# A change to a kernel

A Trainium2 kernel in raw Bass. Each change is traced through the code before it is run; then its result is given, and at the end why.

## The inputs

From the reference program:

~~~python
D_MODEL = 1024
BATCH = 1
SEQ = 512
DEPTH = 1
MLSTM_HEADS = 4
MLSTM_HEAD_DIM = D_MODEL // MLSTM_HEADS
MLSTM_WIDTH = MLSTM_HEADS * MLSTM_HEAD_DIM
MLSTM_CONV = 4
MLSTM_CHUNK = 128
ATTN_GROUPS = ((128, 1), (512, 4), (2048, 16))
ATTN_HEADS_PER_GROUP = 8
ATTN_HEAD_DIM = 64
ATTN_N_GROUPS = len(ATTN_GROUPS)
ATTN_HEADS = ATTN_N_GROUPS * ATTN_HEADS_PER_GROUP
ATTN_WIDTH = ATTN_HEADS * ATTN_HEAD_DIM
ATTN_OUT = ATTN_HEADS_PER_GROUP * ATTN_HEAD_DIM
ATTN_BLOCK = 128
N_BUCKETS = 32
MAX_DISTANCE = 2048
D_FF = -(-8 * D_MODEL // (3 * 256)) * 256
EPS = 1e-6
IN_SIZES = (MLSTM_WIDTH, MLSTM_WIDTH, MLSTM_WIDTH, 2 * MLSTM_HEADS, MLSTM_WIDTH,
            ATTN_WIDTH, ATTN_WIDTH, ATTN_WIDTH, 2 * D_MODEL)
IN_WIDTH = sum(IN_SIZES)
GLA_HEADS = 4
GLA_DK = 128
GLA_DV = 256
GLA_GATE_RANK = 16
GLA_TAU = 16.0
GLA_CHUNK = 64
NSA_HEADS = 8
NSA_GROUPS = 2
NSA_REP = NSA_HEADS // NSA_GROUPS
NSA_DH = 64
NSA_CMP_LEN = 32
NSA_CMP_STRIDE = 16
NSA_SLC_LEN = 64
def setup_inputs(seed=0):
    out = dict(first_inputs(seed))
    for name, value in second_inputs(seed + 1).items():
        if name != "x":
            out[name + "_2"] = value
    return out
def setup_inputs(seed=0):
    import zlib
    import numpy as np
    out = dict(_drawn_inputs(seed))
    spreads = {}
    factors = {'conv_b': 5.586, 'mlstm_norm_g': 4.632, 'nsa_cmp_pe_k_2': 29.98, 'norm_ffn_g': 3.435}
    for name, (base, spread) in spreads.items():
        noise = np.random.default_rng([zlib.crc32(name.encode()), seed]).standard_normal(out[name].shape)
        drawn = base * np.exp(spread * noise) if base else spread * noise
        out[name] = jnp.asarray(drawn.astype(out[name].dtype))
    for name, factor in factors.items():
        out[name] = (out[name] * factor).astype(out[name].dtype)
    return out
~~~

## The kernel

This version passes the check below. Parts that the changes do not touch are left out, as marked.

~~~python
import itertools
import numpy as np
import concourse.bass as bass
from concourse import mybir
from contextlib import ExitStack
D = 1024
S = 512
# ... lines 8 to 18 stand in the diff
WARM_START = 9
EPS = 1e-6
NEG = -1e30
COLS = {}
_at = 0
for _name, _n in [("mix_g", 8), ("conv_w", 64), ("conv_b", 16), ("mnorm", 8), ("ffn_g", 8), ("final_g", 8),
                  ("pre2", 8), ("post2", 8), ("fpre2", 8), ("fpost2", 8), ("balpha", 4), ("glag", 2),
                  ("bif", 2), ("eps", 1), ("one", 1), ("nhalf", 8), ("pek", 16), ("pev", 16)]:
    COLS[_name] = _at
    _at += _n
NCOL = _at
CON = {}
_at = 0
for _name, _n in [("ident", 128), ("mean", 1), ("big", 128), ("ba", 512), ("bc", 124),
                  ("m01", 124), ("glam", 128), ("unfold", 128), ("strip", 4),
                  ("residue", 4)]:
    CON[_name] = _at
    _at += _n
NCON = _at
GLA_FIRST = [("gv", 0), ("gv", 1), ("gr", 0), ("gr", 1), ("gq", 0), ("gk", 0), ("gv", 2)]
GLA_UNITS = [([("gv", 3), ("gq", 1)], [("gk", 1), ("gv", 4)]),
             ([("gv", 5), ("gq", 2), ("gr", 2)], [("gr", 3), ("gk", 2), ("gv", 6)]),
             ([("gv", 7), ("gq", 3), ("gr", 4)], [("gr", 5), ("gk", 3), ("kc", 0)]),
             ([("vc", 0), ("gr", 6), ("gr", 7)], [("nq", 0), ("nq", 1)],
              [("nq", 2), ("nq", 3), ("ks", 0), ("kw", 0), ("vs", 0), ("vw", 0)])]
def unit_order():
    u = []
    def add(name, j, k0=0, k=8):
        u.append((name, j, k0, k))
    def ffn(sfx):
        def down(a, b, js):
# ... lines 50 to 58 stand in the diff
                    for n in ("gate", "up"):
                        add(n + sfx, t)
                        add(n + sfx, t + 1)
                        for x in itertools.islice(behind, 1):
                            down(*x)
            for x in behind:
                down(*x)
            if sfx in PAIRED and b < 22:
                behind = iter([(a, b, (j,)) for j in range(8)])
            elif not sfx:
                down(a, b, range(8))
        if sfx:
            for x in range(6):
                add("last2", x, LAST_K)
    def head(h, between):
        own = [("qm", 0), ("qm", 1), ("km", 0), ("km", 1), ("vm", 0), ("vm", 1)]
        if h == 0:
            own = [own[x] for x in (0, 1, 4, 2, 3, 5)]
        for i, (n, j) in enumerate(own):
            add(n, 2 * h + j)
            if i in between:
                u.append(between[i])
    def pair(hp):
# ... lines 82 to 108 left out
        add("mg", j)
        add("pg", j)
    for j in range(8):
        add("mn", j)
    for j in range(8):
        add("pn", j, 0, 4)
    for j in range(8):
        add("out2", j)
    ffn("2")
    return u
BUSY_DVE = ("qm", "km", "vm", "om", "qa", "ka", "va", "gb", "nq", "kc", "vc", "ks", "vs",
            "kw", "vw", "mg", "pg", "mn", "pb", "pn")
UNITS = unit_order()
AT = {(n, j, k0): i for i, (n, j, k0, nk) in enumerate(UNITS)}
PARTS = {"qm": 2, "km": 2, "vm": 1, "om": 1, "va": 1, "ga": 1, "gb": 1, "pb": 1, "small2": 1, "gk": 2, "gv": 1,
         "gr": 1, "ks": 2, "kw": 2, "vs": 1, "vw": 1, "mg": 1, "mn": 1, "pn": 1}
TOKENS = ("vm", "va", "gk", "gv", "vs", "vw", "small2")
LS_ROWS = [0, 64, 96, 0]
SB = [2, 3, 4]
OB = 5
NSA_PARTS = [(0, (0, 1)), (3, (0,)), (3, (1,)), (2, (0,)), (2, (1,)), (1, (0, 1))]
def lo_on_pool(i):
# ... lines 131 to 143 stand in the diff
        p = pair_start(i)
        if UNITS[i][0] in ("if", "small2"):
            before[i, None] = []
            continue
        if UNITS[i][0] == "last2" and UNITS[i][1] < 4:
            before[i, None] = [("prod", unit_of("up2", 20), 6)]
            continue
        if p is None:
            h += h % 2
            chunks = [((i, None), (h, h + 1), ("unit", i))]
        elif p == i:
            chunks = [((i, c), (h + c,), ("prod", i, c)) for c in range(7)]
        else:
            continue
        for key, at, reader in chunks:
            at = [x % (2 * NW) for x in at]
            slot[key] = at[0]
            before[key] = [x for x in dict.fromkeys(holder[y] for y in at) if x]
            for x in at:
                holder[x] = reader
            h += len(at)
    return slot, before
def place_raw():
    order, user, slot, before = list(range(NR)), {}, {}, {}
    for i, (name, j, k0, nk) in enumerate(UNITS):
        if name in ("if", "small2"):
            continue
        x = order.pop(0)
# ... lines 172 to 193 left out
    def wait_ge(self, sem, value):
        if sem is not None and self.passed.get(id(sem), 0) < value:
            self.passed[id(sem)] = value
            self.eng.wait_ge(sem, value)
# ... lines 198 to 200 left out
class Order:
    def __init__(self):
        self.ring, self.taken, self.turn = [0, 1, 2, 3], 0, 0
        self.holder, self.bank, self.before, self.later = {}, {}, {}, []
# ... lines 205 to 214 left out
    def none(self, *a):
        pass
    hi_products = lo_products = none
    activate = start = load = split = products = evict = after = fold = spread = mean = norm_root = none
    conv_in = conv_on = ones = gates_1 = gates_log = gates_scan = gates_2 = bias_vector = store_vectors = gate_columns = none
    load_max = add_diagonal = scores = weights = numerators = normed = gated = split_ya = none
    enter_attention = load_bias = attention_scores = attention_softmax = attention_turn = attention_out = none
    choose_strips = unfold = shares = split_yb = enter_ffn = two_means = two_roots = enter_gla = log_sigmoids = log_sigmoids_log = log_sigmoids_end = none
    decay = decay_exp = final_norm = gla_scores = gla_updates = gla_states = gla_outs = gla_scaled = gla_gated = none
    split_yg = compress_load = compress_blocks = compress = compress_out = none
    enter_nsa = nsa_scores = nsa_softmax = nsa_scale = nsa_turn = nsa_out = none
    nsa_exp = few_exp = attention_exp = rest_yb = none
    few_scores = few_softmax = few_scale = few_turn = few_out = keep_yn = split_yn = rest_yn = none
    post_factor = post_norm = post_next = post_add = post_sum = behind_root = finish = none
    small_products = small_evict = small_select = keep_warm = gates_products = gates_evict = gates_select = none
    pair_products = pair_keep = pair_held = pair_add = pair_silu = pair_hi = pair_lo = none
    chunk_add = chunk_hi = chunk_lo = forms_x = forms = forms_hi = forms_lo = none
    enter_last = last_products = last_evict = last_fold = last_factor = last_norm = last_add = last_out = none
    x_tokens = o_tokens = tok_products = tok_square = tok_gain = tok_root = tok_final = tok_out = none
class Fill:
# ... lines 235 to 237 left out
    def step(self):
        e = self.e
        while self.work:
# ... lines 241 to 251 left out
            self.work.pop(0)
# ... lines 253 to 262 left out
    def drain(self, last=False):
# ... lines 264 to 271 left out
def decays_on(e):
    while e.steps:
        e.decay_exp(*e.steps.pop(0))
def flush(e, turns=True):
# ... lines 276 to 278 left out
    for what, i, part in now:
        if what == "unit":
# ... lines 281 to 287 left out
            if part < PARTS.get(name, 1):
# ... lines 289 to 307 left out
            e.split_yg(i)
        elif what == "final":
            e.final_norm(i)
            if i < 7:
                e.later.append(("final", i + 1, 1))
def flush_all(e):
    while e.later:
        flush(e)
def ahead(e, i):
    if i + 2 < len(UNITS):
        e.split(i + 2)
    settle(e)
    decays_on(e)
    if i + 5 < len(UNITS):
        e.load(i + 5)
def quarter(e, i, q):
    if q == 0:
        ahead(e, i)
        e.sum_bank("sum", i)
    e.products(i, range(2 * q, 2 * q + 2))
    if q % 2:
        flush(e, not e.turns_apart)
def evict(e, i):
# ... lines 331 to 337 stand in the diff
    ahead(e, i)
    e.sum_bank("sum", i)
    if nk == 6:
        e.products(i, range(6))
    else:
        e.products(i, range(nk // 2))
        flush(e, not e.turns_apart)
        e.products(i, range(nk // 2, nk))
    flush(e, not e.turns_apart)
    evict(e, i)
def lead(e, a, norm, last=True):
    b, c = a + 1, a + 2
    if norm == "n3":
        return lead_two(e, a)
    for q in range(4):
        if q == 0:
            ahead(e, a)
            e.sum_bank("sum", a)
        if q == 3:
            e.turn_bank("mean", norm)
            e.mean(norm)
        e.products(a, range(2 * q, 2 * q + 2))
        if q % 2:
# ... lines 361 to 522 left out
    at = 9
# ... lines 524 to 566 left out
    at, e.turns_apart = unit_of("qa", 1), True
# ... lines 568 to 623 left out
    for j in range(8):
        unit(e, unit_of("ga", j))
        unit(e, unit_of("pa", j))
    e.ring = [0, 1]
    ask(e, 0, 0)
    e.attention_softmax(0, 0)
    e.attention_exp(0, 0)
    attention_blocks(e)
    e.ring = [0, 1, 2, 3]
    for j in range(8):
        unit(e, unit_of("pb", j))
    flush_all(e)
    for j in range(8):
        unit(e, unit_of("out", j))
def ffn(e, sfx, norm):
    e.enter_ffn(sfx)
    at = unit_of("gate" + sfx)
    if norm == "n2":
        lead(e, at, norm)
        at += 3
    else:
        lead_post(e, at)
# ... lines 646 to 652 stand in the diff
    steps = []
    for i in range(at, end):
        nk, p = UNITS[i][3], pair_start(i)
        if p == i:
            steps += [("pair", i, c) for c in range(7)]
        elif p is None and nk == 6:
            steps.append(("unit", i, range(6)))
        elif p is None:
# ... lines 661 to 667 stand in the diff
        done[("prod", i, x) if kind == "pair" else ("unit", i)] = n
    beyond = len(UNITS) if sfx else end + 2
    chunks = [(i, c) for i in range(at + 2, beyond) for c in ([None] if pair_start(i) is None else
# ... lines 671 to 677 stand in the diff
            if x in (0, 1, 2, 6):
                e.sum_bank({0: "sum_z", 1: "sum", 2: "sum", 6: "sum_w"}[x], i + (x == 2))
            e.pair_products(sfx, i, x)
        else:
            if x[0] == 0:
                e.sum_bank("sum", i)
            e.products(i, x)
        now, queue = queue, []
        for what, i2, y in now:
            if what == "silu":
                e.pair_silu(i2, y)
            elif what == "hi":
                e.pair_hi(i2, y)
                queue.append(("lo", i2, y))
            else:
                e.pair_lo(i2, y)
        for y in pending:
            e.chunk_lo(*y)
        pending = []
        while n_hi < len(chunks) and all(done[y] < n for y in W_BEFORE[chunks[n_hi]]):
            while n_add < min(n_hi + 2, len(chunks)):
                e.chunk_add(*chunks[n_add])
                n_add += 1
            e.chunk_hi(*chunks[n_hi])
            pending.append(chunks[n_hi])
# ... lines 703 to 711 stand in the diff
                for y in pending:
                    e.chunk_lo(*y)
                pending = []
            if x[-1] == UNITS[i][3] - 1:
                evict(e, i)
        else:
            gate = UNITS[i][0][0] == "g"
            if x == 0:
                e.pair_keep(i)
            elif x == 4:
                e.pair_held(i)
            elif x > 4:
                e.pair_add(i, x - 5)
                queue.append(("silu" if gate else "hi", i, x - 5))
    for y in pending:
        e.chunk_lo(*y)
    for y in chunks[n_hi:]:
        e.chunk_hi(*y)
        e.chunk_lo(*y)
def last(e):
    e.enter_last()
    for j in range(8):
# ... lines 734 to 770 left out
    at = unit_of("small2")
# ... lines 772 to 808 left out
    last = GLA_UNITS[3][2]
# ... lines 810 to 840 left out
    at = unit_of("mg")
# ... lines 842 to 911 left out
def post(e, name):
# ... lines 913 to 915 left out
    ahead(e, unit_of("gate2"))
# ... lines 917 to 942 left out
def build(nc, xT_d, wst_d, con_d, col_d, relb_d, oh_d, wa2_d, w1_d, w2_d, out_d, scr_d, mx_d):
# ... lines 944 to 948 left out
    AX = mybir.AxisListType.X
    with ExitStack() as ctx:
# ... lines 951 to 954 left out
        HH = sb("HH", [128, 8, 512], r32)
        HL = sb("HL", [128, 8, 512], r32)
        AH = sb("AH", [128, 8, 512], r32)
        AL = sb("AL", [128, 8, 512], r32)
# ... lines 959 to 976 left out
        def at(*name):
            return reached[name] if counted else reached.get(name, (None, 0))
# ... lines 979 to 999 left out
        def f(ap):
            return ap.bitcast(f32)
# ... lines 1002 to 1020 left out
        def plain(which, j, n=512):
            at_ = H_at + 2048 * (8 * "HH HL AH AL".split().index(which) + j)
# ... lines 1023 to 1084 left out
        F1 = parts(14336 if "" in PAIRED else 3072, *[512] * 6)
        OT2 = part(0, 4096).rearrange("p (j t) -> p j t", j=8)
        F2 = parts(0 if "2" in PAIRED else 5632, *[512] * 6)
        TF = part(18432, 1792)
        TH = {sfx: rounded(a, 7168) for sfx, a in (("", 0), ("2", 4096))}
        TL = {sfx: rounded(a, 7168) for sfx, a in (("", 7168), ("2", 11264))}
        def weight(X, i, k):
            o = W_SLOT[i, None] * 512 + k * 128
            return X[:, o // 1024, o % 1024:o % 1024 + 128]
        def whole(X, i, n):
            name, j = UNITS[i][:2]
            if name == "last2" and j < 4:
                return (TH if X is WH else TL)["2"][:, 1024 * j:1024 * j + n]
            return X[:, W_SLOT[i, None] // 2, 0:n]
        def last_weight(X, k, o, n):
            return whole(X, unit_of("last2", 3 * (o // 512) + k // 2, LAST_K), 1024)[:, k % 2 * 512 + o % 512:
                                                                                     k % 2 * 512 + o % 512 + n]
        def chunk(X, i, c):
            h = W_SLOT[i, c]
            return X[:, h // 2, h % 2 * 512:h % 2 * 512 + 512]
        def raw(i):
            return RAW[:, R_SLOT[i], :]
        def raw_chunk(i, c):
            x, o = ((i, 0), (i, 512), (i + 1, 0), (i + 1, 512), (i, 0), (i, 512), (i + 1, 512))[c]
            return raw(x)[:, o:o + 512]
        GATE = parts(18432, 512, 512)
        KEPT, HELD, UP = part(19456, 512), part(19968, 256), VT[:, :]
# ... lines 1112 to 1119 stand in the diff
                "last": [plain("HH", n, LAST_S) for n in range(4)]}
        TMP = {"post2": parts(nsa_at + 8192, 512, 512, 512, 512)}
        SRC = {"post2": NM3}
        ON_DVE = {"post2": (0, 1)}
        LT = [plain("HL", n, LAST_S) for n in range(4)] + [plain("HH", n, LAST_S) for n in range(4, 8)]
        OG, SQT = [plain("HL", 4 + d) for d in (0, 1)], [plain("HL", 6 + d) for d in (0, 1)]
        XTK, GB = [plain("AL", 6 + d) for d in (0, 1)], [plain("AH", 6 + d) for d in (0, 1)]
        TS = GT[:, 0:8]
        R1 = VT[:, :]
        SGT = VT[:, :]
        GG = COL[:, COLS["pre2"]:COLS["pre2"] + 8]
        def moving(name, k0):
            if name in ("qm", "km", "vm", "if", "om", "qa", "ka", "va", "ga", "gb"):
                return HH, HL, "h1"
            if name in ("pa", "pb"):
                return AH, AL, {"pa": "ya", "pb": "yb"}[name]
            if name in ("out", "pg", "pn", "gate2", "up2"):
                return HH, HL, {"out": "mt", "pg": "yg", "pn": "yn", "gate2": "h4", "up2": "h4"}[name]
# ... lines 1138 to 1144 stand in the diff
                return AH, AL, "mt2"
            return AH, AL, "h3"
        def norm_of(name):
            return {"h1": "n1", "h2": "n2", "h3": "n3", "h4": "n5"}[moving(name, 0)[2]]
        def gate_tile(i):
            name, j, k0, nk = UNITS[i]
            if name == "om":
                return so[:, j % 2 * 512:j % 2 * 512 + 512]
            return {"ga": sgt, "gb": gb3[:, j, :], "mg": SGT, "mn": SN3[:, j, :]}[name]
        def ffn_tile(name, j, x):
            return (F2 if name[-1] == "2" else F1)[2 * x + j % 2]
        def by_residue(ap):
            return ap.rearrange("p (r u) -> p u r", r=4)
        def by_time(ap):
            return ap.rearrange("p (u r) -> p u r", r=4)
        def score_column(b):
            return 0 if b else 128
        def last_square(j):
            return SUMS["last"][1 + j % 3 if j else 0]
        def sums(name, n):
            if name == "n1":
                return SUMS[name][n]
            if name == "n5":
# ... lines 1168 to 1172 left out
        def unit_tokens(i):
            name, j, k0, nk = UNITS[i]
# ... lines 1175 to 1185 left out
        class Sync(Order):
# ... lines 1187 to 1198 left out
            def load(s, i):
                name, j, k0, nk = UNITS[i]
                if name == "small2":
                    sp.wait_ge(*at("prod", unit_of("up", 20), 6))
                    S.dma_start(WS, wst_d[i, :, 0:624]).then_inc(*small_in.next("small"))
                    return
                for key in R_BEFORE[i]:
                    sp.wait_ge(*at(*key))
                d = S.dma_start(raw(i)[:, 0:nk * 128], wst_d[i, :, 0:nk * 128])
                d.then_inc(*raw_in[R_SLOT[i]].next("raw", i))
            def store_vectors(s):
                sp.wait_ge(*at("free", "vector", 2))
                d = S.dma_start(scr_d.rearrange("g h i -> h g i"), vecs[0:24, :].rearrange("p (g i) -> p g i", g=3))
                d.then_inc(*vector_out.next("vectors"))
            def load_max(s, hs):
                sp.wait_ge(*at("max_out"))
                for h in hs:
                    if h == 2:
                        sp.wait_ge(*at("gate_m"))
                    elif h == 3:
                        sp.wait_ge(*at("columns_turned"))
                    row = bass.AP(mx_d.tensor, mx_d.offset + 512 * h, [[0, 128], [1, 512]])
                    S.dma_start(MX[h], row).then_inc(*max_in[h].next("max", h))
            def enter_attention(s):
                sp.wait_ge(*at("vectors"))
                sp.wait_ge(*at("summed", 3, 3))
            def load_bias(s, hp):
                if hp > 1:
                    sp.wait_ge(*at("free", "qk", hp - 2, 3, 0))
                for i in (0, 1):
                    for g, a, n in ((2, 0, 128), (1, 128, 128), (0, 256, 256)):
                        src = bass.AP(scr_d.tensor, scr_d.offset + (g * 32 + 2 * hp + i) * 384, [[1, 128], [1, n]])
                        d = S.dma_start(BI[hp % 2][:, 512 * i + a:512 * i + a + n], src)
                        d.then_inc(*bias_in[hp % 2].next("bias", hp, i, g))
            def attention_softmax(s, hp, b):
# ... lines 1234 to 1240 stand in the diff
            def compress_load(s):
                sp.wait_ge(*at("across", 3, 1))
                for c in (0, 1):
                    S.dma_start(W1[c], w1_d[c]).then_inc(*w1_in.next("w1", c))
            def enter_last(s):
                sp.wait_ge(*at("unit", unit_of("down2", 7, 0)))
                for d in (0, 1):
                    S.dma_start(GB[d], wst_d[len(UNITS), :, 512 * d:512 * d + 512]).then_inc(*gain_in.next("gain", d))
            def last_out(s, p):
                sp.wait_ge(*at("x", "last", 2 * p))
                sp.wait_ge(*at("x", "last", 2 * p + 1))
                o = out_d[:, 2 * LAST_S * p:2 * LAST_S * (p + 1)].rearrange("p (j t) -> p j t", j=2)
                S.dma_start(o, XT[:, 2 * p:2 * p + 2, 0:LAST_S]).then_inc(*out_done[0].next("out", p))
            def tok_out(s, d):
                if d == 0:
                    sp.wait_ge(*at("tok_final", d))
                    S.dma_start(out_d[:, 3072:3584], OG[d]).then_inc(*out_done[0].next("out", "tok", d))
            def finish(s):
                sp.wait_ge(*at("out", "tok", 0))
                sp.wait_ge(*at("out", "tok", 1))
        class Tensor(Order):
            def start(s):
# ... lines 1263 to 1272 left out
            def products(s, i, ks):
                name, j, k0, nk = UNITS[i]
                XH, XL, x = moving(name, k0)
                out = PS[:, s.bank["sum", i], :]
                for k in ks:
                    wh, wl = weight(WH, i, k), weight(WL, i, k)
                    if k == 0:
                        s.free("sum", i)
                        pe.wait_ge(*at("lo", i))
                    pe.wait_ge(*at(x, "lo", k))
                    T.matmul(out, wh, XH[:, k, :], start=k == 0, stop=False)
                    T.matmul(out, wh, XL[:, k, :], start=False, stop=False)
                    m = T.matmul(out, wl, XH[:, k, :], start=False, stop=k == nk - 1)
                    if k == nk - 1:
                        m.then_inc(*unit_sum.next("unit", i))
            def gates_products(s, r):
                b = s.bank["gates",]
                pe.wait_ge(*at("gates", "scaled"))
                for k in range(4 * r, 4 * r + 4):
                    pe.wait_ge(*at("x", (0, 1, 2, 2, 3, 3, 4, 4)[k]))
                    o = k % 4 * 32
                    t = T.matmul(PS[o:o + 32, b, :], WG[:, 32 * k:32 * k + 32], XT[:, k, :], start=r == 0, stop=r == 1)
                if r:
                    t.then_inc(*pe_done["mlstm"].next("gates", "sum"))
            def small_products(s, r):
                b = s.bank["small",]
                if r == 0:
# ... lines 1300 to 1306 stand in the diff
                    t.then_inc(*pe_done["gla"].next("small", "sum"))
            def small_select(s, i):
                s.free("sum", i)
                pe.wait_ge(*at("free", "small"))
                t = T.matmul(PS[0:112, s.bank["sum", i], :], WS[:, 512:624], small_sums, start=True, stop=True)
                t.then_inc(*unit_sum.next("unit", i))
            def gates_select(s):
                s.free("sum", 2)
                pe.wait_ge(*at("free", "gates"))
                t = T.matmul(PS[0:36, s.bank["sum", 2], :], WG[:, 256:292], gate_sums, start=True, stop=True)
                t.then_inc(*unit_sum.next("unit", 2))
            def hi_products(s, i, k):
                name, j, k0, nk = UNITS[i]
                XH, XL, x = moving(name, k0)
                out = PS[:, s.bank["sum", i], :]
                if k == 0:
                    s.free("sum", i)
                    pe.wait_ge(*at("lo", i))
                pe.wait_ge(*at(x, "hi", k))
                T.matmul(out, weight(WH, i, k), XH[:, k, :], start=k == 0, stop=False)
                T.matmul(out, weight(WL, i, k), XH[:, k, :], start=False, stop=False)
            def lo_products(s, i, k):
                name, j, k0, nk = UNITS[i]
                XH, XL, x = moving(name, k0)
                pe.wait_ge(*at(x, "lo", k))
                T.matmul(PS[:, s.bank["sum", i], :], weight(WH, i, k), XL[:, k, :], start=False, stop=False)
            def pair_products(s, sfx, i, c):
# ... lines 1334 to 1342 left out
                for m in range(4):
                    pe.wait_ge(*at("forms", "lo", sfx, m, 0))
                    pe.wait_ge(*at("forms", "lo", sfx, m, 1))
# ... lines 1346 to 1383 left out
            def last_products(s, j, ks):
                out = PS[:, s.bank["last", j], 0:LAST_S]
                s.free("last", j)
                for k in ks:
# ... lines 1388 to 1390 left out
                    T.matmul(out, wh, AH[:, k, 0:LAST_S], start=k == 0, stop=False)
                    T.matmul(out, wh, AL[:, k, 0:LAST_S], start=False, stop=False)
                    m = T.matmul(out, wl, AH[:, k, 0:LAST_S], start=False, stop=k == 5)
# ... lines 1394 to 1400 left out
            def o_tokens(s, d):
                b = s.bank["tok", d]
                s.free("tok", d)
                for n in range(4):
                    pe.wait_ge(*at("free", "sum", unit_of("down2", 4 * d + n, 8)))
                    T.matmul(PS[:, b, 128 * n:128 * n + 128], OT2[:, 4 * d + n, LAST_S:512], ident(), start=n == 0,
                             stop=False, is_transpose=True)
            def tok_products(s, d, ks):
                out = PS[:, s.bank["tok", d], :]
                for k in ks:
                    xh, xl = AH[:, k, LAST_S:512], AL[:, k, LAST_S:512]
# ... lines 1412 to 1687 left out
        class Scalar(Order):
            def start(s):
# ... lines 1690 to 1695 left out
                for js in ((0,), (1,), (2, 3), (4, 5, 6, 7)):
                    for j in js:
                        act.wait_ge(*at("x", (0, 1, 2, 2, 3, 3, 4, 4)[j]))
                        s.scaled_hi("h1", HH, j, XT[:, j, :], col("mix_g", j))
# ... lines 1700 to 1711 left out
            def scaled_hi(s, x, X, j, src, g):
                t = A.activation(X[:, j, :], src, ACT.Copy, scale=g)
# ... lines 1714 to 1736 left out
            def forms_hi(s, sfx, m):
                act.wait_ge(*at("forms", sfx, m))
                t = A.activation(TH[sfx][:, 1792 * m:1792 * m + 1792], TF, ACT.Copy, scale=1.0)
                t.then_inc(*act_done["ffn"].next("forms", "hi", sfx, m))
# ... lines 1741 to 1776 left out
                t = A.activation(RB, RB, ACT.Exp, scale=-0.5)
                t.then_inc(*act_done["norm"].next("free", "spread", "n3"))
            def activate(s, i):
                j = UNITS[i][1]
                act.wait_ge(*at("free", "sum", i))
                t = A.activation(th2, rr[:, j % 2 * 512:j % 2 * 512 + 512], ACT.Tanh, scale=0.5)
                t.then_inc(*act_done["attn"].next("tanh", i))
            def evict(s, i):
                name, j, k0, nk = UNITS[i]
                if name in ("om", "ga", "gb", "mg", "mn"):
                    act.wait_ge(*at("free", "sum", i))
                    x = gate_tile(i)
                    A.activation(x, x, ACT.Tanh, scale=0.5).then_inc(*act_done["attn"].next("tanh", i))
                elif name == "small2":
                    act.wait_ge(*at("free", "sum", i))
                    t = A.activation(gts[0:24, :], gts[0:24, :], ACT.Tanh, scale=0.5)
                    t.then_inc(*act_done["attn"].next("tanh", i))
                elif name == "out":
                    act.wait_ge(*at("free", "sum", i))
                    s.scaled_hi("h2", AH, j, XT[:, j, :], col("ffn_g", j))
                    s.square("n2", j, XT[:, j, :])
                elif name in ("gate", "gate2"):
                    act.wait_ge(*at("free", "sum", i))
# ... lines 1800 to 1806 stand in the diff
                elif name == "out2":
                    act.wait_ge(*at("unit", i))
                    if j < 7:
                        s.square("post2", j, PS[:, s.bank["sum", i], :])
                        return
                    act.wait_ge(*at("acc", "post2", 5))
                    for h in (0, 1):
                        t = A.activation(sums("post2", j)[:, 256 * h:256 * h + 256],
                                         PS[:, s.bank["sum", i], 256 * h:256 * h + 256], ACT.Square)
                        t.then_inc(*act_done["norm"].next(*(("sq", "post2", j) if h else ("sq", "post2", j, 0))))
            def after(s, i, p):
                name, j, k0, nk = UNITS[i]
                if name in ("qm", "km") and p == 1:
                    act.wait_ge(*at("conv", i, 3))
                    A.activation(th_, yc, ACT.Tanh, scale=0.5).then_inc(*act_done["mlstm"].next("tanh", i))
                elif name == "down":
                    act.wait_ge(*at("free", "sum", i))
                    s.scaled_hi("h3", AH, j, XT[:, j, :], GG[:, j:j + 1])
                    s.square("n3", j, XT[:, j, :])
                    s.square("n4", j, XT[:, j, :], col("final_g", j))
                elif name in ("ks", "kw") and p == 1:
                    act.wait_ge(*at("blocks", 1))
                    act.wait_ge(*at("free", "sum", i))
# ... lines 1830 to 1832 left out
                elif name in ("pb", "pn"):
                    x, X, src = ("mt", HH, MG3) if name == "pb" else ("mt2", AH, NM3)
                    act.wait_ge(*at("merged", i))
                    s.scaled_hi(x, X, j, src[:, j, :], 1.0)
# ... lines 1837 to 1877 left out
            def split_ya(s, h):
                for j in (0, 1):
                    act.wait_ge(*at("free", "hm", h, j))
                    t = A.activation(AH[:, 2 * h + j, :], ya[j], ACT.Copy, scale=1.0)
# ... lines 1882 to 1904 left out
            def rest_yb(s, hp):
                act.wait_ge(*at("yb", hp))
                t = A.activation(AH[:, hp, :], yb, ACT.Copy, scale=1.0)
# ... lines 1908 to 1923 left out
            def decay_exp(s, h, p):
# ... lines 1925 to 1929 left out
                elif p == 1:
                    act.wait_ge(*at("rest", h))
# ... lines 1932 to 1943 left out
            def split_yg(s, h):
                for j in (0, 1):
                    act.wait_ge(*at("free", "on", h, j))
                    t = A.activation(HH[:, 2 * h + j, :], yf[j], ACT.Copy, scale=1.0)
# ... lines 1948 to 1985 left out
            def split_yn(s, j):
                act.wait_ge(*at("free", "npv", j))
                act.wait_ge(*at("unit", unit_of("pg", 7)))
                t = A.activation(HH[:, j, :], NQ[j], ACT.Copy, scale=1.0)
                t.then_inc(*act_done["nsa"].next("yn", "hi", j))
            def post_next(s, name, j):
                if name == "post2":
                    act.wait_ge(*at("x", name, j))
                    s.scaled_hi("h4", HH, j, XT[:, j, :], col("fpre2", j))
# ... lines 1995 to 2014 left out
        class Vector(Order):
            def start(s):
# ... lines 2017 to 2021 left out
                for j in range(8):
# ... lines 2023 to 2028 left out
                    s.scaled_lo("h1", HH, HL, j, XT[:, j, :], col("mix_g", j))
# ... lines 2030 to 2090 left out
            def forms_x(s, sfx, m):
                g = "fpre2" if sfx else "ffn_g"
                dve.wait_ge(*at("free", "spread", "n5" if sfx else "n2"))
                if m:
                    dve.wait_ge(*at("forms", "lo", sfx, m - 1, 0))
                    dve.wait_ge(*at("forms", "lo", sfx, m - 1, 1))
# ... lines 2097 to 2102 left out
                t.then_inc(*dve_done["ffn"].next("forms", "x", sfx, m))
            def forms(s, sfx, m):
                T0, T1, T2, T3, T4, T5, T6 = (TF[:, 256 * n:256 * n + 256] for n in range(7))
                dve.wait_ge(*at("forms", "x", sfx, m))
                V.tensor_tensor(T1, T3, VT[:, 0:256], ALU.subtract)
                t = V.tensor_tensor(T4, VT[:, 0:256], T0, ALU.subtract)
                t.then_inc(*dve_done["ffn"].next("forms", "t1", sfx, m))
                dve.wait_ge(*at("forms", "t1", sfx, m))
                t = V.tensor_tensor(T5, T4, T3, ALU.subtract)
                t.then_inc(*dve_done["ffn"].next("forms", "t2", sfx, m))
                dve.wait_ge(*at("forms", "t2", sfx, m))
                t = V.tensor_tensor(T6, T2, T5, ALU.add)
                t.then_inc(*dve_done["ffn"].next("forms", sfx, m))
            def forms_lo(s, sfx, m):
                a = 1792 * m
                dve.wait_ge(*at("forms", "hi", sfx, m))
                t = V.tensor_tensor(TL[sfx][:, a:a + 1024], TF[:, 0:1024], f(TH[sfx][:, a:a + 1024]), ALU.subtract)
                t.then_inc(*dve_done["ffn"].next("forms", "lo", sfx, m, 0))
# ... lines 2121 to 2125 left out
            def pair_add(s, i, n):
# ... lines 2127 to 2131 left out
                    t = V.tensor_tensor(KEPT[:, 256:512], PS[:, s.bank["sum", i + 1], 256:512], HELD, ALU.add)
# ... lines 2133 to 2142 left out
                if name[0] == "u":
                    dve.wait_ge(*at("free", "sum", i + n))
                    dve.wait_ge(*at("silu", unit_of("gate" + name[2:], j)))
# ... lines 2146 to 2154 left out
            def two_means(s):
# ... lines 2156 to 2161 left out
                dve.wait_ge(*at("free", "sum", unit_of("up", 21)))
# ... lines 2163 to 2184 left out
            def evict(s, i):
                name, j, k0, nk = UNITS[i]
# ... lines 2187 to 2204 left out
                    scale, view = 0.125 if name == "qa" else None, by_time if j > 3 else None
                    s.scaled(i, by_residue(dst) if view else dst, 0, 128, scale, view).then_inc(*bank_read.next(*free))
                elif name in ("pa", "pg"):
                    gate = unit_of({"pa": "ga", "pg": "mg"}[name], j)
                    dve.wait_ge(*at("unit", i))
                    dve.wait_ge(*at("gate", gate))
                    t = V.tensor_tensor((MG3 if name == "pa" else NM3)[:, j, :], gate_tile(gate), src, ALU.mult)
                    t.then_inc(*bank_read.next(*free))
                elif name in ("pb", "pn"):
                    gate, M = (unit_of("gb", j), MG3) if name == "pb" else (unit_of("mn", j), NM3)
                    x = gate_tile(gate)
                    dve.wait_ge(*at("unit", i))
                    dve.wait_ge(*at("gate", gate))
                    V.tensor_tensor(x, x, src, ALU.mult).then_inc(*bank_read.next(*free))
                    dve.wait_ge(*at(*free))
                    t = V.tensor_tensor(M[:, j, :], M[:, j, :], x, ALU.add)
                    t.then_inc(*dve_done["attn"].next("merged", i))
                elif name == "out":
                    dve.wait_ge(*at("unit", i))
                    V.tensor_tensor(XT[:, j, :], XT[:, j, :], src, ALU.add).then_inc(*bank_read.next(*free))
                    s.scaled_lo("h2", AH, AL, j, XT[:, j, :], col("ffn_g", j))
                elif name in ("gate", "gate2"):
# ... lines 2227 to 2239 stand in the diff
                elif name == "down2":
                    dve.wait_ge(*at("unit", i))
                    if k0 == 0:
                        V.tensor_copy(OT2[:, j, :], src).then_inc(*bank_read.next(*free))
                    else:
                        dve.wait_ge(*at("free", "sum", unit_of("down2", j, k0 - 8)))
                        V.tensor_tensor(OT2[:, j, :], OT2[:, j, :], src, ALU.add).then_inc(*bank_read.next(*free))
                elif name == "small2":
                    t = s.scaled(i, alr[0:112, :], 0, 112)
                    t.then_inc(*dve_done["gla"].next("alpha"))
                    s.scaled(i, gts[0:24, :], 32, 56).then_inc(*bank_read.next(*free))
                elif name == "gv":
                    s.scaled(i, vtm).then_inc(*bank_read.next(*free))
                elif name == "gq":
                    dve.wait_ge(*at("unit", i))
                    dve.wait_ge(*at("eb", j))
                    t = V.scalar_tensor_tensor(out=qe[j % 2], in0=src, scalar=float(128 ** -0.5), in1=EB[j % 2],
                                               op0=ALU.mult, op1=ALU.mult)
                    t.then_inc(*bank_read.next(*free))
                elif name == "gk":
                    if j:
                        dve.wait_ge(*at("kd", j - 1))
# ... lines 2262 to 2288 left out
            def conv_on(s, i):
                name, j, k0, nk = UNITS[i]
# ... lines 2291 to 2302 left out
            def after(s, i, p):
                name, j, k0, nk = UNITS[i]
# ... lines 2305 to 2313 left out
                elif name in ("om", "ga", "gb", "mg", "mn"):
                    x = gate_tile(i)
                    dve.wait_ge(*at("tanh", i))
                    V.tensor_scalar(x, x, 0.5, 0.5, ALU.mult, ALU.add).then_inc(*dve_done["attn"].next("gate", i))
                elif name == "down":
                    dve.wait_ge(*at("gg"))
                    dve.wait_ge(*at("free", "sum", i))
                    s.scaled_lo("h3", AH, AL, j, XT[:, j, :], GG[:, j:j + 1])
                elif name in ("pb", "pn"):
                    x, XH, XL, src = ("mt", HH, HL, MG3) if name == "pb" else ("mt2", AH, AL, NM3)
                    s.rest_of(x, XH, XL, j, src[:, j, :])
                elif name == "gr":
# ... lines 2326 to 2328 left out
                    t.then_inc(*dve_done["gla"].next("gate", i))
# ... lines 2330 to 2429 left out
            def gated(s, h, j):
                dve.wait_ge(*at("hm_turned", h, j))
                dve.wait_ge(*at("gate", unit_of("om", 2 * h + j)))
# ... lines 2433 to 2435 left out
            def split_ya(s, h):
                for j in (0, 1):
                    dve.wait_ge(*at("free", "hm", h, j))
                    s.rest_of("ya", AH, AL, 2 * h + j, ya[j])
# ... lines 2440 to 2509 left out
            def rest_yb(s, hp):
                s.rest_of("yb", AH, AL, hp, yb)
# ... lines 2512 to 2527 left out
            def decay(s, h, p):
# ... lines 2529 to 2537 left out
                elif p == 1:
# ... lines 2539 to 2541 left out
                    V.tensor_tensor(w3, w3[:, :, 63:64].to_broadcast([128, 8, 64]), w3, ALU.subtract).then_inc(
                        *dve_done["gla"].next("rest", h))
# ... lines 2544 to 2578 left out
            def gla_gated(s, h, j):
                dve.wait_ge(*at("on_turned", h, j))
                dve.wait_ge(*at("gate", unit_of("gr", 2 * h + j)))
# ... lines 2582 to 2584 left out
            def split_yg(s, h):
                for j in (0, 1):
                    dve.wait_ge(*at("free", "on", h, j))
                    s.rest_of("yg", HH, HL, 2 * h + j, yf[j])
# ... lines 2589 to 2684 left out
            def rest_yn(s, j):
                s.rest_of("yn", HH, HL, j, NQ[j])
# ... lines 2687 to 2695 left out
            def post_next(s, name, j):
                if name == "post2":
                    dve.wait_ge(*at("x", name, j))
                    s.scaled_lo("h4", HH, HL, j, XT[:, j, :], col("fpre2", j))
            def last_evict(s, j):
                dve.wait_ge(*at("last", j))
                dve.wait_ge(*at("free", "sum", unit_of("down2", j, 8)))
                x = OT2[:, j, 0:LAST_S]
                t = V.tensor_tensor(x, x, PS[:, s.bank["last", j], 0:LAST_S], ALU.add)
# ... lines 2705 to 2751 left out
        class Pool(Order):
# ... lines 2753 to 2779 left out
            def forms_lo(s, sfx, m):
                a = 1792 * m
                pool.wait_ge(*at("forms", "hi", sfx, m))
                t = G.tensor_tensor(TL[sfx][:, a + 1024:a + 1792], TF[:, 1024:1792],
                                    f(TH[sfx][:, a + 1024:a + 1792]), ALU.subtract)
                t.then_inc(*pool_done["ffn"].next("forms", "lo", sfx, m, 1))
            def after(s, i, p):
                name, j, k0, nk = UNITS[i]
                if name == "down":
# ... lines 2789 to 2794 left out
            def evict(s, i):
                name, j, k0, nk = UNITS[i]
                if name in ("out", "out2"):
                    s.add_up({"out": "n2", "out2": "post2"}[name], j)
                elif name in ("gate", "gate2"):
                    pool.wait_ge(*at("free", "spread", norm_of(name)))
                    pool.wait_ge(*at("silu", i))
                    t = G.tensor_tensor(ffn_tile(name, j, 1), ffn_tile(name, j, 0), RB, ALU.mult)
# ... lines 2803 to 2844 left out
        sp = pe = act = dve = pool = Waits(Mute())
# ... lines 2846 to 2850 left out
        V, A, T, G, S = nc.vector, nc.scalar, nc.tensor, nc.gpsimd, nc.sync
        sp, act, pool, dve, pe = Waits(S), Waits(A), Waits(G), Waits(V), Waits(T)
# ... lines 2853 to 2868 left out
def constant_tables():
# ... lines 2870 to 2876 left out
    end = 16 * np.arange(31) + 31
    for n in range(4):
        t = 128 * n + p[:, None]
        ok = end[None, :] <= t
        con[:, CON["bc"] + 31 * n:CON["bc"] + 31 * n + 31] = np.where(ok, -(t - end[None, :]), NEG)
# ... lines 2882 to 2924 left out
def pack_units(inputs):
# ... lines 2926 to 2934 left out
    m.update({"pa": inputs["w_proj_a"][0], "pb": inputs["w_proj_b"][0], "out": inputs["w_out"][0],
              "gate": inputs["w_gate"][0], "up": inputs["w_up"][0], "down": inputs["w_down"][0],
              "pg": inputs["w_proj_gla_2"][0],
              "pn": inputs["w_proj_nsa_2"][0].reshape(2, 4, 64, 1024).transpose(1, 0, 2, 3).reshape(512, 1024), "out2": inputs["w_out_2"][0],
              "gate2": inputs["w_ffn_gate_2"][0], "up2": inputs["w_ffn_up_2"][0], "down2": inputs["w_ffn_down_2"][0]})
# ... lines 2940 to 2942 left out
    for i, (name, j, k0, nk) in enumerate(order):
        if name == "last2":
            w[i] = pack_last(m["down2"], j)
# ... lines 2946 to 2952 left out
        blk = m[name][k0 * 128:(k0 + nk) * 128, j * 128:(j + 1) * 128]
# ... lines 2954 to 3019 left out
~~~

## The check

Each version is built for the chip and then run in the instruction-level simulator with its race detector on. The run must end, and the outputs must be finite and agree with the reference within bounds. A version can fail by a data race, a semaphore race, a deadlock, NaN or inf, wrong values, a read of memory that it has not written, or a refusal by the build. The simulator fills memory that was never written with NaN and refuses most reads of bytes that still belong to an earlier tile.

## Change 1, to the kernel above

~~~diff
--- before.py
+++ after.py
@@ -8,11 +8,11 @@
 DFF = 2816
 NR = 3
 NW = 3
-FFN_PARTS = [(0, 8), (8, 16), (16, 22)]
+FFN_PARTS = {"": [(0, 6), (6, 14), (14, 22)], "2": [(0, 8), (8, 16), (16, 22)]}
 LAST_K = 16
 LAST_S = 384
 PAIRED = ("", "2")
-PAIR_FROM = 8
+PAIR_FROM = {"": 6, "2": 8}
 CHUNKS = ("a11", "a12", "s1", "a22", "s2", "s4", "s3")
 FORM = (0, 2, 4, 6, 5, 3, 1)
 LO_ON_POOL = ()
@@ -50,9 +50,9 @@
             for j in js:
                 add("down" + sfx, j, a, b - a)
         behind = iter(())
-        for a, b in FFN_PARTS:
+        for a, b in FFN_PARTS[sfx]:
             for t in range(a, b):
-                if sfx not in PAIRED or t < PAIR_FROM:
+                if sfx not in PAIRED or t < PAIR_FROM[sfx]:
                     add("gate" + sfx, t)
                     add("up" + sfx, t)
                 elif t % 2 == 0:
@@ -131,13 +131,15 @@
     return i % 2 == 1 and i > 3 and i != 7 and UNITS[i][0] in BUSY_DVE
 def unit_of(name, j=0, k0=0):
     return AT[(name, j, k0)]
+def part_of(name, j):
+    return [a for a, b in FFN_PARTS["2" if name[-1] == "2" else ""] if a <= j][-1]
 def turned_in(name):
     return 2 if name == "gk" else 1
 def pair_start(i):
     name, j = UNITS[i][:2]
     if name[-1] == "2":
-        return i - j % 2 if name in ("gate2", "up2") and "2" in PAIRED and j >= PAIR_FROM else None
-    return i - j % 2 if name in ("gate", "up") and "" in PAIRED and j >= PAIR_FROM else None
+        return i - j % 2 if name in ("gate2", "up2") and "2" in PAIRED and j >= PAIR_FROM["2"] else None
+    return i - j % 2 if name in ("gate", "up") and "" in PAIRED and j >= PAIR_FROM[""] else None
 def place_weights():
     slot, before, holder, h = {}, {}, [None] * (2 * NW), 0
     for i in range(len(UNITS)):
@@ -331,7 +333,7 @@
     e.evict(i)
     if UNITS[i][0] == "gr":
         e.fresh = i
-    if UNITS[i][0] in PARTS or UNITS[i][:1] + UNITS[i][2:3] == ("down", 16):
+    if UNITS[i][0] in PARTS or UNITS[i][:1] + UNITS[i][2:3] == ("down", 14):
         e.later.append(("unit", i, 1))
 def unit(e, i):
     nk = UNITS[i][3]
@@ -646,7 +648,7 @@
         at += 4
     if sfx in PAIRED:
         return ffn_pairs(e, sfx, at)
-    end = unit_of("down", 7, 16) + 1
+    end = unit_of("down", 7, 14) + 1
     for i in range(at, end):
         unit(e, i)
 def pair_steps(at, end):
@@ -661,7 +663,7 @@
             steps += [("unit", i, range(nk // 2)), ("unit", i, range(nk // 2, nk))]
     return steps
 def ffn_pairs(e, sfx, at):
-    end = unit_of("down2", 7, 8) + 1 if sfx else unit_of("down", 7, 16) + 1
+    end = unit_of("down2", 7, 8) + 1 if sfx else unit_of("down", 7, 14) + 1
     steps = pair_steps(at, end)
     done = {("unit", i): -1 for i in range(at)}
     for n, (kind, i, x) in enumerate(steps):
@@ -671,7 +673,8 @@
                                                               range(7) if pair_start(i) == i else [])]
     for i in range(at + 5, len(UNITS) if sfx else end + 5):
         e.load(i)
-    forms = [(f, m) for m in range(4) for f in (e.forms_x, e.forms, e.forms_hi, e.forms_lo, e.none)]
+    forms = [(f, m) for m in range(4) for f in (e.forms_x, e.forms, e.forms_hi, e.forms_lo, e.none)
+             if sfx or f != e.none]
     n_hi, n_add, pending, queue = 0, 0, [], []
     for n, (kind, i, x) in enumerate(steps):
         if kind == "pair":
@@ -703,9 +706,12 @@
             n_hi += 1
             if chunks[n_hi - 1][0] >= end:
                 break
-        if n > 1 and forms:
+        if n > (1 if sfx else -1) and forms:
             f, m = forms.pop(0)
             f(sfx, m)
+            if not sfx and len(forms) == 15:
+                f, m = forms.pop(0)
+                f(sfx, m)
         if kind == "unit":
             flush(e, not e.turns_apart)
             if len(x) == 6:
@@ -1112,8 +1118,8 @@
         twice_held = bass.AP(HELD.tensor, HELD.offset, [list(HELD.ap[0]), [0, 2], [1, 256]])
         def f_tiles(i):
             name, j = UNITS[i][:2]
-            a = j // 8 * 8
-            on_h = (name[-1] == "2") == (a == 8)
+            a = part_of(name, j)
+            on_h = (name[-1] == "2") == (a in (6, 8))
             return f"f2{a}" if name[-1] == "2" else f"f{a}", HH if on_h else AH, HL if on_h else AL, j - a
         SUMS = {"n1": parts(13836, *[512] * 8), "n2": [SS0[:, 0:512], SS0[:, 512:1024], SS1[:, 0:512]],
                 "n3": parts(0, 512, 512, 512), "n4": parts(1536, 512, 512, 512), "post2": parts(0, 512, 512, 512),
@@ -1138,7 +1144,7 @@
             if name in ("gate", "up"):
                 return AH, AL, "h2"
             if name == "down":
-                return (AH, AL, "f8") if k0 == 8 and "" in PAIRED else (HH, HL, f"f{k0}")
+                return (AH, AL, "f6") if k0 == 6 else (HH, HL, f"f{k0}")
             if name == "down2":
                 return (HH, HL, "f28") if k0 == 8 and "2" in PAIRED else (AH, AL, f"f2{k0}")
             if name == "out2":
@@ -1234,7 +1240,7 @@
                 if b == 3 and hp < 2:
                     s.load_bias(hp + 2)
             def enter_gla(s):
-                sp.wait_ge(*at("free", "sum", unit_of("down", 0, 16)))
+                sp.wait_ge(*at("free", "sum", unit_of("down", 0, 14)))
                 for g in LS_ROWS[:3]:
                     S.dma_start(wa2[g:g + 16, :], wa2_d).then_inc(*wa2_in.next("wa2", g))
                 S.dma_start(w2s, w2_d).then_inc(*w2_in.next("w2"))
@@ -1300,7 +1306,7 @@
                     s.free("small")
                     pe.wait_ge(*at("small", "scaled"))
                 for k in (2 * r, 2 * r + 1):
-                    pe.wait_ge(*at("free", "sum", unit_of("down", k, 16)))
+                    pe.wait_ge(*at("free", "sum", unit_of("down", k, 14)))
                     o = k % 2 * 64
                     t = T.matmul(PS[o:o + 64, b, :], WS[:, 64 * k:64 * k + 64], XT[:, k, :], start=r == 0, stop=r == 3)
                 if r == 3:
@@ -1800,7 +1806,7 @@
                     x = ffn_tile(name, j, 0)
                     A.activation(x, x, ACT.Silu, scale=1.0).then_inc(*act_done["ffn"].next("silu", i))
                 elif name in ("up", "up2"):
-                    x, X, a = ("f", HH, j // 8 * 8) if name == "up" else ("f2", AH, j // 8 * 8)
+                    x, X, a = ("f", HH, part_of(name, j)) if name == "up" else ("f2", AH, part_of(name, j))
                     act.wait_ge(*at("free", "sum", i))
                     t = A.activation(X[:, j - a, :], ffn_tile(name, j, 2), ACT.Copy, scale=1.0)
                     t.then_inc(*act_done["ffn"].next(f"{x}{a}", "hi", j - a))
@@ -2227,13 +2233,13 @@
                     s.scaled(i, ffn_tile(name, j, 0)).then_inc(*bank_read.next(*free))
                 elif name in ("up", "up2"):
                     x, XH, XL = ("f", HH, HL) if name == "up" else ("f2", AH, AL)
-                    a, p = j // 8 * 8, ffn_tile(name, j, 2)
+                    a, p = part_of(name, j), ffn_tile(name, j, 2)
                     dve.wait_ge(*at("unit", i))
                     dve.wait_ge(*at("silu2", i - 1))
                     V.tensor_tensor(p, ffn_tile(name, j, 1), src, ALU.mult).then_inc(*bank_read.next(*free))
                     s.rest_of(f"{x}{a}", XH, XL, j - a, p)
                 elif name == "down":
-                    last = unit_of("down", j, k0 - 8) if k0 else unit_of("out", j)
+                    last = unit_of("down", j, part_of("up", k0 - 1)) if k0 else unit_of("out", j)
                     dve.wait_ge(*at("unit", i))
                     dve.wait_ge(*at("free", "sum", last))
                     V.tensor_tensor(XT[:, j, :], XT[:, j, :], src, ALU.add).then_inc(*bank_read.next(*free))
~~~

### Trace

1. The hunks in diff order.
   - `FFN_PARTS` and `PAIR_FROM` become dicts. The first FFN gets parts (0,6), (6,14), (14,22) with pairs from tile 6. The second keeps its values.
   - `unit_order` indexes both dicts by `sfx`.
   - `part_of` is new, and `pair_start` uses the dicts.
   - `evict`, `ffn`, `ffn_pairs`, `enter_gla` and `small_products`: key `("down", j, 16)` becomes 14.
   - `forms` list in `ffn_pairs`: entries equal to `e.none` are filtered out when `sfx` is empty.
   - Forms start: at n = 0 for the first FFN, with a second pop when 15 entries remain.
   - `f_tiles` and the Scalar and Vector `evict`: part bases come from `part_of`; `moving` goes by `k0`; names are f0, f6, f14; buffers are HH/HL and AH/AL.
   - Vector `down`: the previous partial sum is found by `part_of("up", k0 - 1)`.

2. Unit list for the first FFN. Tiles 0 to 5 give 12 unpaired units. Part (6,14) has four pairs and, by `islice(behind, 1)` after each of gate and up, places 4 × 2 = 8 downs of k0 = 0 (nk = 6). Part (14,22) places 8 downs of k0 = 6. `down(14, 22, range(8))` ends it. The keys (down, j, 0), (down, j, 6) and (down, j, 14) all exist, and `unit_of("up", 20)` is still an even pair start, so the wait in `load` for small2 still resolves.

3. Names and buffers. For up, `on_h = (False) == (a in (6, 8))` gives HH for a = 0 and 14, and AH for 6. `moving` for down gives AH/"f6" at k0 == 6 and otherwise HH with f0 or f14. These agree. For up2, a = 0, 8, 16 gives AH, HH, AH, the first two as `moving` for down2 expects.
   - Does f14 overwrite f0 in HH while a k0 = 0 down still reads it? The last such down stands before pair gate 14 in the PE queue. The Trainium skill's TensorE page states that matmuls start and complete in program order, and f14 derives from later pair sums. Closed.
   - `part_of("up", 5)` = 0 and `part_of("up", 13)` = 6, so `last` names the right earlier down. Closed.

4. Weight halves, 2·NW = 6. A pair takes 7, a skip aligns, a down takes 2. With a pair at 0..6 and a down at 8, 9, the next pair is at 10..16. Its c0 takes half 4 (reader c4), c3 takes half 1 (reader c1), c4 and c5 take halves 2 and 3 (reader the down). Each reader's step precedes the use. A down of nk = 6 takes one step instead of two, and the `len(x) == 6` branch empties `pending` in that step. No fault here.

5. Scratch overlap. `TF` is at 18432..20224, over GATE, KEPT and HELD. Must the forms finish before the first pair? Intended count: `at` is gate + 3, that is up 1, leaving 9 unpaired units of two steps, n = 0..17. Sixteen entries, two of them at n = 0, would end at n = 14. `pair_products` waits for all eight "forms lo" names, so the pair's sums come afterwards. As intended this would fit.

6. What does the list hold really? `e` is one engine's object: `Sync(Order)`, `Tensor(Order)`, `Scalar(Order)`, `Vector(Order)` and `Pool(Order)` each define only their own methods, and `Order` sets `forms_x = forms = forms_hi = forms_lo = ... = none`. Each engine runs the plan on its own instance, emitting only its own queue. So for an engine that does not override a method, `e.forms_x` is a bound method with the same function and the same object as `e.none`. Then `f != e.none` is False, and the filter drops that entry too, not only the idle fifth entry.
   - Vector overrides `forms_x`, `forms` and `forms_lo`: 12 entries.
   - Scalar overrides `forms_hi`: 4 entries on the printed lines.
   - Pool overrides `forms_lo`: 4 on the printed lines.
   - Tensor shows none of them in its printed part.

   The test `len(forms) == 15` is met by none of these lists, since it needs all 16 entries to survive.

7. This corrects step 5: the engines no longer place the forms at the same step. Vector: `forms_x` 0 at n = 0, `forms` 0 at 1, `forms_lo` 0 at 2, `forms_x` 1 at 3, `forms` 1 at 4. Scalar: `forms_hi` 0 at n = 0, `forms_hi` 1 at n = 1, then m = 2 and 3 at n = 2 and 3.

8. Is a shifted order harmless, merely a longer stall? Trace n = 0 and 1, both of unit up 1. `if n > (1 if sfx else -1) and forms` stands before `if kind == "unit"`, where `flush` and, at the last k, `evict(e, i)` follow.
   - Scalar queue: `forms_hi(0)`, `forms_hi(1)`, then evict(up 1), which writes HH[:, 1, :] and increments ("f0", "hi", 1).
   - `forms_hi(1)` begins `act.wait_ge(*at("forms", sfx, m))` with m = 1. That increment is the last line of Vector's `forms(s, sfx, 1)`.
   - Vector queue at n = 1: `forms(0)`, then evict(up 1), which ends with `s.rest_of(f"{x}{a}", XH, XL, j - a, p)`, the low part of f0 slot 1. Only at n = 4 comes `forms(1)`.

   `rest_of` has its body left out. It takes XH, and the low part is the source minus the high part that Scalar writes (the pattern printed in `forms_lo`, which waits for its "hi"). It therefore has to follow ("f0", "hi", 1).

9. The cycle: Scalar stands at `forms_hi(1)` until Vector reaches n = 4. Vector stands at `rest_of` of up 1 at n = 1 until Scalar passes `forms_hi(1)` and runs its evict(up 1). The Trainium skill's PSUM page gives the ScalarE and VectorE queues as strict FIFO, so neither goes past its wait. Nothing else increments either value.

10. Could an unseen Scalar `forms_x` override save it? With entries x, hi per m, `forms_hi(2)` would fall at n = 5, ahead of evict(up 2) on Scalar, while Vector has `forms(2)` at n = 7, after its evict(up 2) at n = 5. The same cycle arises one tile later. Pool's `forms_lo(1)`, moved before its evict work, only adds more stalled waits.

11. Weighing. The renamed parts, tiles and halves in steps 2 to 4 hold on the printed lines. The filter misaligns the forms between engines, and the wait cycle between Scalar and Vector follows on every schedule, before any pair or any output is reached. The forecast is a deadlock early in the first FFN.

Verdict before the run: it deadlocks (chance of passing: 4 in 100).

### Result

The version deadlocked.

~~~text
DeadlockException: Deadlock detected!
simulate(): machine quiescent with 53 timeline(s) still parked — deadlock:
  core 0 I-11432: parked on SemWait { wait: SyncWait { sync_type: semaphore, id: 103, ant_name: Some("weight_lo"), wait_mode: sem_ge_imm, wait_value: Some(76), wait_reg: None }, receive_overhead_ns: 29 }
  core 0 I-114
~~~

## Trying a fix

Steps 6 to 9 found it: `f != e.none` also drops methods an engine inherits as `none`. I-11432, parked on semaphore 103 `weight_lo` for 76, is likely downstream of that cycle; the message is cut after it. A repair can drop the idle entry by position.

~~~diff
--- before.py
+++ after.py
@@ -674,6 +674,6 @@
     for i in range(at + 5, len(UNITS) if sfx else end + 5):
         e.load(i)
-    forms = [(f, m) for m in range(4) for f in (e.forms_x, e.forms, e.forms_hi, e.forms_lo, e.none)
-             if sfx or f != e.none]
+    idle = (e.none,) if sfx else ()
+    forms = [(f, m) for m in range(4) for f in (e.forms_x, e.forms, e.forms_hi, e.forms_lo) + idle]
     n_hi, n_add, pending, queue = 0, 0, [], []
     for n, (kind, i, x) in enumerate(steps):
~~~

Every engine now holds 16 entries, so two pop at n = 0 and the last at n = 14, before the first pair at n = 18. `forms_hi` 1 falls at n = 5 on Scalar, after `forms` 1 at n = 4 on Vector, so the cycle is gone. The risks are a left-out line that still names part 8 or 16, and an earlier reader of `TF` or `TH` that the start at n = 0 now meets. Chance of passing: 73 in 100.

The patched version passed the check.

The run confirms that dropping the idle entry by position cures the deadlock, and that no left-out line naming part 8 or 16 and no earlier reader of `TF` or `TH` fails the check. It was not run on a chip. The patch adds no wait and gives up nothing: new parts and the start at n = 0 stay. That `weight_lo` was downstream remains likely, and the filter stands at no other printed place.

## Why change 1 failed

The deciding rule comes from the code plus the Trainium skill's PSUM page: each engine replays the plan into its own queue, and those of ScalarE and VectorE are strict FIFO, so a wait there placed ahead of work that its producer needs first can never be met. Before the change the list was not filtered: all engines held the same entries, no-ops included, and these kept the steps aligned. A chip would most likely hang as well, since the cycle lies in the program's own waits (not run).

The trace in hindsight. The forecast of a deadlock was right. Step 6 decided it, and steps 7 to 9 turn the unequal lists into a cycle; their n values recount. Steps 8 and 9 rest on the left-out body of `rest_of`, and step 6 on Scalar methods in left-out lines, a doubt step 10 covers for `forms_x`. The patched version, which keeps the new parts, tiles and early start, bears out steps 2 to 5 in the simulator. The message does not name the Scalar–Vector pair.

To carry over. Where several engines replay one plan through a class whose unused methods are all the same no-op, check that a filter or length test on that plan gives every engine the same list, or that the shifted steps close no cycle of waits, since dropping entries by comparison with the no-op can shift each engine's steps differently.
